# Conditioned block: convolution and state-space mixer, gated feed-forward, final norm

A Trainium2 kernel in raw Bass, and a series of changes to it. Each change is traced through the code, then its result is given.

The kernel runs a prologue and then two loops over blocks of 512 rows: the `mix` loop writes its result to the scratch `x2_d`, and the `ffn` loop reads that back and writes `out_d`. `pool` splits each weight chunk into a high and a low part for the matmuls of `pe`, whose results in eight PSUM banks are taken out by `act` and `dve`. `sp` loads weights, while `act` issues the row loads and stores as well as the activations. Step counters `tensor`, `scal` and `vec` order the compute engines against each other. DMAs have their own semaphores, among them four `x2_out[i]` for the stores into `x2_d` and `final_out` for the stores into `out_d`; in the passing kernel each of these starts with one increment from a memset of `pool`.

## The kernel

This version passes the check below. Parts that the changes do not touch are left out, as marked.

~~~python
from contextlib import ExitStack
import numpy as np
import concourse.bass as bass
from concourse import mybir
ALU = mybir.AluOpType
ACT = mybir.ActivationFunctionType
F32 = mybir.dt.float32
F32R = mybir.dt.float32r
BF16 = mybir.dt.bfloat16
I32 = mybir.dt.int32
P = 128
EPS = 1e-6
class Steps:
    def __init__(self, sem, phases):
        self.sem, self.at, self.base, self.per, self.names = sem, {}, {}, {}, {}
        total = 0
        for phase, times, segments in phases:
            n = 0
            names = []
            for seg, rep in segments:
                for j, name in enumerate(seg):
                    assert (phase, name) not in self.at, name
# ... lines 23 to 28 left out
    def step(self, phase, name):
        want = self.names[phase][self.next[phase]]
        assert want == name, f"{phase}: {name} where {want} stands"
        self.next[phase] += 1
        return self.sem, 1
    def after(self, phase, b, name, it=0):
        at, width = self.at[phase, name]
        return self.sem, self.base[phase] + at + b * self.per[phase] + it * width
    def before(self, phase, b, name, it=0):
        at, width = self.at[phase, name]
        round_ = self.per[phase] if it is None else width
        v = self.base[phase] + at - round_
        assert v >= 0, (phase, name, v)
        return self.sem, v + b * self.per[phase] + (0 if it is None else it * width)
    def start(self, phase, b):
        return self.sem, self.base[phase] + b * self.per[phase]
    def finished(self):
        for phase, n in self.next.items():
            assert n == len(self.names[phase]), (phase, self.names[phase][n])
def build(nc, x, c, w_ada, b_ada, norm1_g, w_in, conv_w, conv_b, conv_ln_g, conv_ln_b, conv_proj,
          ssm_a_re, ssm_a_im, ssm_b_re, ssm_b_im, ssm_c_re, ssm_c_im, ssm_d, ssm_log_dt, ssm_glu,
          w_out, norm2_g, w_ffn_in, w_ffn_out, final_g, out):
    SEQ, D = x.shape[1], x.shape[2]
    TAPS, CW = conv_w.shape[1], conv_w.shape[2]
    G, NST, HG = ssm_b_re.shape[1:]
    FF = w_ffn_out.shape[1]
    SW = G * HG
    TB = 512
    NB = SEQ // TB
    TT = TB // P
    KD = D // P
    KC = CW // P
    KS = SW // P
    KF = FF // P
    T = P // HG
    NC = TB // T
    GQ = 512 // NC
    NQ = G // GQ
    GT = P // HG
    HALO = TAPS - 1
    CH = 1024
    HALF = D // 2
    ADA = 3
    RAW, SPL = 3, 2
    assert 2 * NST == P and KC == 4 and KS == 4 and KD == 8 and NQ == 4 and x.shape[0] == 1
    assert KF % 2 == 0 and GT == T
    o_ssm, o_gl = 2 * CW, 2 * CW + SW
    MIX_CHUNKS = [("in", o_ssm + m * P) for m in range(KS)]
    for m in range(KC):
        MIX_CHUNKS += [("in", m * P), ("in", CW + m * P)]
    MIX_CHUNKS += [("in", o_gl + i * P) for i in range(2 * KD)]
    for p in range(KD // 2):
# ... lines 81 to 83 left out
    NMIX = len(MIX_CHUNKS)
    FI = KF // 2
    NFFN = 2 * KF + 2 * (KF // 2)
    assert NMIX % (RAW * SPL) == 0 and NFFN % (RAW * SPL) == 0
    x2_d = nc.dram_tensor("x2_scratch", (SEQ, D), F32).ap()
    us_d = nc.dram_tensor("us_scratch", (SW, T, NC), F32).ap()
    ys_d = nc.dram_tensor("ys_scratch", (SW, T, NC), F32).ap()
    wt_d = nc.dram_tensor("wt_scratch", (P, G, P), F32).ap()
    vk_d = nc.dram_tensor("vk_scratch", (P, G, 2, P), F32).ap()
# ... lines 93 to 100 left out
    with ExitStack() as ctx:
        cursor = [(nc.sbuf_base + 63) // 64 * 64]
        def place(name, shape, dtype=F32, at=None):
            size = int(np.prod(shape[1:])) * (2 if dtype == BF16 else 4)
            off = cursor[0] if at is None else at
            t = nc.alloc_sbuf_tensor_at(name, list(shape), dtype, offset=off)
            if at is None:
                cursor[0] = (off + size + 63) // 64 * 64
            return t
# ... lines 110 to 123 left out
        turn = place("turn", [P, P])
        mean_w = place("mean_w", [P, P])
        zero1 = place("zero1", [P, 1])
        eps1 = place("eps1", [P, 1])
        half_pi = place("half_pi", [P, 1])
        sign = place("sign", [P, 1])
        nsign = place("nsign", [P, 1])
# ... lines 131 to 141 left out
        cwt = place("cwt", [P, KC, TAPS])
        carry = place("carry", [P, G])
        ctmp = place("ctmp", [P, G])
        mag_t = place("mag_t", [P, G])
# ... lines 146 to 197 left out
        dvec = place("dvec", [HG, G])
        zrow = place("zrow", [HG, P])
        cbc = place("cbc", [P, KD, P])
        ddiag = place("ddiag", [HG, G, HG])
# ... lines 202 to 213 left out
        bank = [ctx.enter_context(nc.psum_tensor(f"bank{i}", [P, 512], F32)) for i in range(8)]
        Z, Q = [0, 1, 2, 3], [4, 5, 6, 7]
        def sem(name):
            return ctx.enter_context(nc.semaphore(name))
        R = range
# ... lines 219 to 223 left out
        GL = [0, 2, 5, 7]
# ... lines 225 to 246 left out
        ADA_KINDS = [0, 1, 2, 3, 4, 5]
# ... lines 248 to 266 left out
        CUT = [0, 7, 8, 26, TAPS]
# ... lines 268 to 293 left out
        def is_z(n):
            return n[0] in "uzh" or n[:2] in ("gl", "cp") or n[:2] in ("fg", "fu")
# ... lines 296 to 342 left out
        xr_in = [sem(f"xr_in{s}") for s in R(4)]
        x2_out = [sem(f"x2_out{s}") for s in R(4)]
        x3_in, final_out = sem("x3_in"), sem("final_out")
        vectors_in = sem("vectors_in")
        small_in = sem("small_in")
# ... lines 348 to 368 left out
        def chunk_used(phase, b, n, it=0):
            return tensor.after(phase, b, chunk_no[phase, n])
        block = ctx.enter_context(nc.Block())
        @block.vector
        def _(dve):
            v = nc.vector
            def link(ins, name=None):
                mark["n"] = mark.get("n", 0) + 1
                ins.then_inc(pro_v, 1)
                dve.wait_ge(pro_v, mark["n"])
                if name:
                    mark[name] = mark["n"]
            dve.wait_ge(consts, 9)
            TWO_PI = 2 * np.pi
            c1_ = float(np.float32(6.28125))
            c2_ = float(np.float32(TWO_PI - 6.28125))
            MAGIC = float(1.5 * 2 ** 23)
            PI_ = float(np.float32(3.1415925))
            def reduce_angle(dst, src, tmp):
                link(v.tensor_scalar(tmp, src, float(1 / TWO_PI), MAGIC, ALU.mult, ALU.add))
                link(v.tensor_scalar(tmp, tmp, MAGIC, None, ALU.subtract))
                link(v.scalar_tensor_tensor(out=dst, in0=tmp, scalar=-c1_, in1=src, op0=ALU.mult, op1=ALU.add))
                link(v.scalar_tensor_tensor(out=dst, in0=tmp, scalar=-c2_, in1=dst, op0=ALU.mult, op1=ALU.add))
                link(v.tensor_scalar(dst, dst, PI_, -PI_, ALU.min, ALU.max))
            def angles(table, tmp, angle, n, name):
                flat = lambda a: a.rearrange("p a b -> p (a b)")
                steps = iota_f[:, 0:n].unsqueeze(2).broadcast_to([P, n, G])
                link(v.tensor_tensor(table[:, 0, :, :], steps, angle.unsqueeze(1).broadcast_to([P, n, G]), ALU.mult))
                reduce_angle(flat(table[:, 0, :, :]), flat(table[:, 0, :, :]), flat(tmp[:, :, :]))
                x_ = flat(table[:, 0, :, :])
                link(v.scalar_tensor_tensor(out=flat(table[:, 1, :, :]), in0=x_, scalar=-1.0, in1=x_,
                                            op0=ALU.mult, op1=ALU.min), name)
            def wait_self(phase, b, name, it=0):
                dve.wait_ge(*vec.after(phase, b, name, it))
            def split(hi, lo, src, steps, phase, b, it=0):
                v.tensor_copy(hi, src).then_inc(*vec.step(phase, steps[0]))
                wait_self(phase, b, steps[0], it)
                v.tensor_tensor(lo, src, hi.bitcast(F32), ALU.subtract).then_inc(*vec.step(phase, steps[1]))
            def norm_scale(phase, b):
                dve.wait_ge(*scal.after(phase, b, "ns3"))
                v.tensor_scalar(ss[:], ss[:], 1.0 / D, EPS, ALU.mult, ALU.add).then_inc(*vec.step(phase, "nms"))
                dve.wait_ge(*scal.after(phase, b, "nsd"))
                v.reciprocal(rs[:], sd[:]).then_inc(*vec.step(phase, "nr"))
                wait_self(phase, b, "nr")
                for i in R(TT):
                    v.tensor_scalar(xs[:, i, :], xs[:, i, :], rs[:, i:i + 1], None, ALU.mult)\
                        .then_inc(*vec.step(phase, f"nx{i}"))
            def h_split(phase, b, k):
                dve.wait_ge(*scal.after(phase, b, f"h{k}"))
                split(h_hi[:, k, :], h_lo[:, k, :], tr[k % 4][:], hh(k), phase, b)
# ... lines 419 to 455 left out
            norm_scale("pro", 0)
            link(v.tensor_scalar(ph, th, float(T), None, ALU.mult))
            reduce_angle(ph, ph, t0)
            angles(karg, ktmp, ph, NC + 1, "kargs")
# ... lines 460 to 482 left out
            def by_h(a):
                return a.unsqueeze(2).broadcast_to([P, G, HG])
# ... lines 485 to 508 left out
            with dve.Fori(0, NB) as b:
# ... lines 510 to 526 left out
                def quarter(a, q, lo, hi_):
                    return a[:, q * GQ:(q + 1) * GQ, lo:hi_]
                def table(t, q, lo, hi_):
                    return t[:, lo:hi_, q * GQ:(q + 1) * GQ].rearrange("p k g -> p g k")
                def by_g(a):
                    return a.rearrange("p (g k) -> p g k", g=GQ)
# ... lines 533 to 539 left out
                for q in R(NQ):
                    wait_self("mix", b, f"Rc{q}")
                    v.tensor_tensor(quarter(wst, q, 1, NC + 1), quarter(wst, q, 1, NC + 1), by_g(dt_[q][:]),
                                    ALU.add).then_inc(*vec.step("mix", f"Rs{q}"))
                v.tensor_copy(wst[:, :, 0], carry[:]).then_inc(*vec.step("mix", "in"))
                for g in R(G):
                    if g == 0:
                        wait_self("mix", b, "in")
                    v.tensor_tensor_scan(wst[:, g, 1:], mag_t[:, g:g + 1].broadcast_to([P, NC]), wst[:, g, 1:],
                                         carry[:, g:g + 1], ALU.mult, ALU.add).then_inc(*vec.step("mix", f"sc{g}"))
                conv(1)
                for q in R(NQ):
# ... lines 552 to 557 left out
                v.tensor_tensor(ctmp[:], bank[plan["mix", "dc"]][:, 0:G], sin_t[:, NC, :], ALU.mult)\
                    .then_inc(*vec.step("mix", "dc1"))
                v.tensor_tensor(carry[:], wst[:, :, NC], cos_t[:, NC, :], ALU.mult).then_inc(*vec.step("mix", "dc2"))
                for q in R(NQ):
                    wait_self("mix", b, f"Dc{q}")
                    v.tensor_tensor(quarter(wst, q, 0, NC), quarter(wst, q, 0, NC), by_g(dt_[q][:]),
                                    ALU.subtract).then_inc(*vec.step("mix", f"Ds{q}"))
                wait_self("mix", b, "dc2")
                v.tensor_tensor(carry[:], carry[:], ctmp[:], ALU.subtract).then_inc(*vec.step("mix", "dc3"))
                conv(2)
                for m in R(KS):
# ... lines 569 to 631 left out
            with dve.Fori(0, NB) as b:
# ... lines 633 to 661 left out
                dve.wait_ge(*scal.after("ffn", b, f"fq{TT - 1}"))
                v.tensor_scalar(ss[:], ss[:], 1.0 / D, EPS, ALU.mult, ALU.add).then_inc(*vec.step("ffn", "fms"))
                dve.wait_ge(*scal.after("ffn", b, "fsd"))
                v.reciprocal(rs[:], sd[:]).then_inc(*vec.step("ffn", "fr"))
# ... lines 666 to 671 left out
        def _(act):
# ... lines 673 to 701 left out
            def load_xs(src, row):
                for i in R(TT):
                    act.dma_start(xs[:, i, :], src[bass.ds(row + i * P, P), :]).then_inc(xs_in, 16)
            def norm_stats(phase, b, n_loads):
                act.wait_ge(xs_in, n_loads)
                for i in R(TT):
                    if i:
                        act.wait_ge(*scal.after(phase, b, f"ns{i - 1}"))
                    s.activation(junk[:], xs[:, i, :], ACT.Square, accum_out=ss[:, i:i + 1])\
                        .then_inc(*scal.step(phase, f"ns{i}"))
                act.wait_ge(*vec.after(phase, b, "nms"))
                s.activation(sd[:], ss[:], ACT.Sqrt).then_inc(*scal.step(phase, "nsd"))
            def h_tile(phase, b, k, slot, which, free):
                act.wait_ge(*tensor.after(phase, b, f"h{k}"))
                if free:
                    act.wait_ge(*free)
                s.activation(tr[slot][:], bank[plan[phase, f"h{k}"]][:], ACT.Identity, scale=scale[which][:, k:k + 1],
                             bias=mod[:, 2 * which * KD + k:2 * which * KD + k + 1]).then_inc(*scal.step(phase, f"h{k}"))
# ... lines 720 to 730 left out
            s.activation(jexp[:], jexp[:], ACT.Exp).then_inc(*scal.step("pro", "ej"))
            s.activation(mag_t[:], sv[:, 4, :], ACT.Exp, scale=float(T)).then_inc(*scal.step("pro", "m8"))
            s.activation(jei[:], jarg[:, 0, :, :], ACT.Sin).then_inc(*scal.step("pro", "sj"))
            s.activation(jer[:], jarg[:, 1, :, :], ACT.Sin, bias=half_pi[:, 0:1]).then_inc(*scal.step("pro", "cj"))
            act.wait_ge(pro_v, mark["kargs"])
            s.activation(sin_t[:], karg[:, 0, :, :], ACT.Sin).then_inc(*scal.step("pro", "sk"))
            s.activation(cos_t[:], karg[:, 1, :, :], ACT.Sin, bias=half_pi[:, 0:1]).then_inc(*scal.step("pro", "ck"))
            act.wait_ge(pro_v, mark["scale0"])
            act.wait_ge(*scal.after("pro", 0, "ck"))
            for k in R(KD):
                h_tile("pro", 0, k, k % 4, 0, vec.after("pro", 0, f"hl{k - 4}") if k >= 4 else None)
            for n in R(8):
                act.wait_ge(*tensor.after("pro", 0, f"wt{n}"))
                s.activation(wm[:, 4 * n:4 * n + 4, :, :].rearrange("p g s h -> p (g s h)"), bank[n % 4][:], ACT.Copy)\
                    .then_inc(*scal.step("pro", f"wt{n}"))
            for n in R(8):
                act.wait_ge(*tensor.after("pro", 0, f"kk{n}"))
                s.activation(kst[:, 4 * n:4 * n + 4, :, :].rearrange("p g s h -> p (g s h)"), bank[n % 4][0:HG, :],
                             ACT.Copy).then_inc(*scal.step("pro", f"kk{n}"))
            act.wait_ge(*scal.after("pro", 0, "wt7"))
            act.dma_start(wt_d, wm[:].rearrange("p g s h -> p g (s h)")).then_inc(mat_out, 16)
            act.wait_ge(pro_v, mark["vm"])
            act.dma_start(vk_d[:, :, 0, :], vm[:, :, 1:, :].rearrange("p g s h -> p g (s h)")).then_inc(mat_out, 16)
            act.wait_ge(pro_v, mark["kst"])
            for t in R(T):
                rows = vk_d[t * HG:(t + 1) * HG, :, 1, :]
                act.dma_start(rows[:, :, t * HG:], kst[:, :, 0:T - t, :].rearrange("p g s h -> p g (s h)"))\
                    .then_inc(mat_out, 16)
                if t:
                    act.dma_start(rows[:, :, 0:t * HG],
                                  zrow[:, 0:t * HG].unsqueeze(1).broadcast_to([HG, G, t * HG])).then_inc(mat_out, 16)
            with act.Fori(0, NB) as b:
                for m in R(KS):
                    act.wait_ge(*tensor.after("mix", b, f"us{m}"))
                    s.activation(uz[:, m, :, :].rearrange("p s c -> p c s"),
                                 bank[plan["mix", f"us{m}"]][:].rearrange("p (c s) -> p c s", s=T), ACT.Copy)\
                        .then_inc(*scal.step("mix", f"us{m}"))
                    act.wait_ge(*scal.after("mix", b, f"us{m}"))
                    act.dma_start(us_d[m * P:(m + 1) * P], uz[:, m, :, :]).then_inc(uz_out, 16)
                act.wait_ge(uz_out, 64 * (b + 1))
                for t in R(T):
                    act.dma_start(u8[t * HG:(t + 1) * HG, :, :], us_d[:, t, :].rearrange("(g h) c -> h g c", h=HG))\
                        .then_inc(u8_in, 16)
                for m in R(KC):
                    act.wait_ge(*tensor.after("mix", b, f"ug{m}"))
                    s.activation(tr[m][:], bank[plan["mix", f"ug{m}"]][:], ACT.Sigmoid)\
                        .then_inc(*scal.step("mix", f"ug{m}"))
                for q in R(NQ):
                    act.wait_ge(*tensor.after("mix", b, f"S{q}"))
                    s.activation(wst[:, q * GQ:(q + 1) * GQ, 1:], bank[plan["mix", f"S{q}"]][:]
                                 .rearrange("p (g k) -> p g k", g=GQ), ACT.Copy).then_inc(*scal.step("mix", f"S{q}"))
                def gate(i):
                    act.wait_ge(*tensor.after("mix", b, f"gl{i}"))
                    dst = (sg_c if i < KD else sg_s)[:, i % KD, :]
                    s.activation(dst, bank[plan["mix", f"gl{i}"]][:], ACT.Sigmoid).then_inc(*scal.step("mix", f"gl{i}"))
                for i in R(GL[3]):
                    gate(i)
                for q in R(NQ):
                    act.wait_ge(*tensor.after("mix", b, f"Y{q}"))
                    s.activation(u8[:, q * GQ:(q + 1) * GQ, :], bank[plan["mix", f"Y{q}"]][:]
                                 .rearrange("p (g k) -> p g k", g=GQ), ACT.Copy).then_inc(*scal.step("mix", f"Y{q}"))
                    if q == NQ - 1:
                        act.wait_ge(*scal.after("mix", b, f"Y{q}"))
                        for t in R(T):
                            act.dma_start(ys_d[:, t, :].rearrange("(g h) c -> h g c", h=HG),
                                          u8[t * HG:(t + 1) * HG, :, :]).then_inc(y_out, 16)
                    gate(GL[3] + q)
                act.wait_ge(y_out, 16 * T * (b + 1))
                act.dma_start(yz[:], ys_d.rearrange("(m p) s c -> p m s c", p=P)).then_inc(yz_in, 16)
                load_xs(x_d, (b + 1) % NB * TB)
                for i in R(TT):
                    act.wait_ge(x2_out[i], 1 + 16 * 2 * b)
                    act.dma_start(xr[i][:], x_d[bass.ds(b * TB + i * P, P), 0:HALF]).then_inc(xr_in[i], 16)
                for i in R(GL[3] + NQ, 2 * KD - 2):
                    gate(i)
                act.wait_ge(yz_in, 16 * (b + 1))
                for m in R(KS):
                    s.activation(tr[m][:].rearrange("p (c s) -> p c s", s=T),
                                 yz[:, m, :, :].rearrange("p s c -> p c s"), ACT.Gelu_apprx_tanh)\
                        .then_inc(*scal.step("mix", f"ge{m}"))
                gate(2 * KD - 2)
                gate(2 * KD - 1)
                def gate_b(p):
                    for m in pair(p):
                        act.wait_ge(*tensor.after("mix", b, f"zb{m}"))
                        act.wait_ge(*vec.after("mix", b, f"ms{m - 2}" if p else f"ysl{m}"))
                        s.activation(tr[m % 2][:], bank[plan["mix", f"zb{m}"]][:], ACT.Sigmoid)\
                            .then_inc(*scal.step("mix", f"zb{m}"))
                gate_b(0)
                for m in R(KC):
                    act.wait_ge(*vec.after("mix", b, f"cen{m}"))
                    s.activation(sq[:, m, :], yc[:, m, :], ACT.Square).then_inc(*scal.step("mix", f"sq{m}"))
                gate_b(1)
                act.wait_ge(*tensor.after("mix", b, "ln2"))
                s.activation(dt_[2][:], bank[plan["mix", "ln2"]][:], ACT.Sqrt, bias=eps1[:, 0:1])\
                    .then_inc(*scal.step("mix", "lsd"))
                norm_stats("mix", b, 64 * (b + 2))
                for m in R(KC):
                    act.wait_ge(*vec.after("mix", b, f"nm{m}"))
                    act.wait_ge(*vec.after("mix", b, f"ysl{2 + m}" if m < 2 else f"ynl{m - 2}"))
                    s.activation(tr[2 + m % 2][:], yc[:, m, :], ACT.Silu, scale=cvec[:, 1, m:m + 1],
                                 bias=cvec[:, 2, m:m + 1]).then_inc(*scal.step("mix", f"si{m}"))
                    if m == 1:
                        gate_b(2)
                gate_b(3)
                for k in R(KD):
                    h_tile("mix", b, k, k % 4, 0,
                           vec.after("mix", b, f"hl{k - 4}" if k >= 4 else f"ms{6 + k}" if k < 2 else f"ynl{k}"))
                for f in R(2):
                    for i in R(TT):
                        act.wait_ge(*vec.after("mix", b, f"ob{f}{i}"))
                        act.dma_start(x2_d[bass.ds(b * TB + i * P, P), f * HALF:(f + 1) * HALF], xr[i][:])\
                            .then_inc(x2_out[i], 16)
                    if f == 0:
                        for i in R(TT):
                            act.wait_ge(x2_out[i], 1 + 16 * (2 * b + 1))
                            act.dma_start(xr[i][:], x_d[bass.ds(b * TB + i * P, P), HALF:]).then_inc(xr_in[i], 16)
            act.wait_ge(*tensor.after("mix", NB - 1, f"h{KD - 1}"))
            for i in R(TT):
                act.wait_ge(x2_out[i], 1 + 16 * 2)
            load_xs(x2_d, 0)
            norm_stats("mid", 0, 64 * (NB + 2))
            for k in R(KD):
                h_tile("mid", 0, k, k % 4, 1, vec.after("mid", 0, f"hl{k - 4}") if k >= 4 else
                       vec.after("mix", NB - 1, f"hl{KD - 1}"))
            for i in R(TT):
                act.wait_ge(x2_out[i], 1 + 16 * 2 * NB)
            act.dma_start(fgb[:], final_g.partition_broadcast(P)).then_inc(fg_in, 16)
            with act.Fori(0, NB) as b:
                act.wait_ge(final_out, 1 + 64 * b)
                act.dma_start(x3[:], x2_d[bass.ds(b * TB, TB), :].rearrange("(i p) d -> p i d", p=P))\
                    .then_inc(x3_in, 16)
                load_xs(x2_d, ((b + 1) % NB) * TB)
                with act.Fori(0, FI) as it:
                    for j in R(2):
                        act.wait_ge(*tensor.after("ffn", b, f"fg{j}", it))
                        act.wait_ge(*vec.before("ffn", b, f"fm{j}", it))
                        s.activation(tr[j][:], bank[plan["ffn", f"fg{j}"]][:], ACT.Silu)\
                            .then_inc(*scal.step("ffn", f"fs{j}"))
                norm_stats("ffn", b, 64 * (b + NB + 3))
                for k in R(KD):
                    h_tile("ffn", b, k, k % 4, 1, vec.after("ffn", b, f"hl{k - 4}") if k >= 4 else
                           vec.after("ffn", b, "fm1", FI - 1))
                for i in R(TT):
                    act.wait_ge(*vec.after("ffn", b, f"pb1{i}"))
                    act.wait_ge(*scal.after("ffn", b, f"fq{i - 1}" if i else "nsd"))
                    s.activation(junk[:], x3[:, i, :], ACT.Square, accum_out=ss[:, i:i + 1])\
                        .then_inc(*scal.step("ffn", f"fq{i}"))
                act.wait_ge(*vec.after("ffn", b, "fms"))
                s.activation(sd[:], ss[:], ACT.Sqrt).then_inc(*scal.step("ffn", "fsd"))
                for i in R(TT):
                    act.wait_ge(*vec.after("ffn", b, f"fx{i}"))
                    act.dma_start(out_d[bass.ds(b * TB + i * P, P), :], x3[:, i, :]).then_inc(final_out, 16)
            act.wait_ge(final_out, 1 + 64 * NB)
        @block.tensor
        def _(pe):
            t = nc.tensor
            pe.wait_ge(consts, 9)
            pe.wait_ge(vectors_in, mark["vectors"])
            for n, src in enumerate((nat_a, nat_v, nat_w)):
                rows = src.shape[0]
                t.transpose(bank[n][:, 0:rows], src[:], ident[0:rows, 0:rows]).then_inc(*tensor.step("pro", f"v{n}"))
            pe.wait_ge(small_in, mark["small"])
            for n in R(2):
                for j in R(4):
                    ins = t.transpose(bank[3 + n][:, j * P:(j + 1) * P], cx[:, n, j, :], ident[:])
                ins.then_inc(*tensor.step("pro", f"ct{n}"))
            def modulation(lo, hi):
                for n in R(lo, hi):
                    pe.wait_ge(ada_in[n % ADA], 16 * (n // ADA + 1))
                    if n >= 4:
                        pe.wait_ge(ada_done, n - 3)
                    dst, slab = bank[4 + n % 4], ada[n % ADA]
                    if ADA_KINDS[n // 4] in (2, 5):
                        for k in R(KD):
                            ins = t.matmul(dst[:, 0:256], cbc[:, k, :], slab[:, k, :], start=(k == 0),
                                           stop=(k == KD - 1))
                    else:
                        for j in R(2):
                            for k in R(KD):
                                ins = t.matmul(dst[:, j:j + 1], slab[:, k, j * P:(j + 1) * P], cact[:, k:k + 1],
                                               start=(k == 0), stop=(k == KD - 1))
                    ins.then_inc(*tensor.step("pro", f"ada{n}"))
            def transposes(phase, b, k, free=True):
                if free:
                    pe.wait_ge(*bank_free(phase, b, f"h{k}"))
                if k == 0:
                    pe.wait_ge(*vec.after(phase, b, f"nx{TT - 1}"))
                for i in R(TT):
                    ins = t.transpose(bank[plan[phase, f"h{k}"]][:, i * P:(i + 1) * P], xs[:, i, k * P:(k + 1) * P],
                                      ident[:])
                ins.then_inc(*tensor.step(phase, f"h{k}"))
            pe.wait_ge(pro_v, mark["cc"])
            pe.wait_ge(*scal.after("pro", 0, "cs"))
            modulation(0, 8)
            for k in R(KD):
                if k >= 4:
                    pe.wait_ge(*scal.after("pro", 0, f"h{k - 4}"))
                transposes("pro", 0, k, free=False)
            pe.wait_ge(pro_v, mark["cbc"])
            modulation(8, 16)
            pe.wait_ge(pro_v, mark["wm"])
            for n in R(8):
                pe.wait_ge(*scal.after("pro", 0, f"wt{n - 4}" if n >= 4 else f"h{4 + n}"))
                for j in R(4):
                    ins = t.transpose(bank[n % 4][:, j * P:(j + 1) * P],
                                      wm[:, 4 * n + j, :, :].rearrange("p s h -> p (s h)"), ident[:])
                ins.then_inc(*tensor.step("pro", f"wt{n}"))
            modulation(16, 24)
            pe.wait_ge(pro_v, mark["vm"])
            for n in R(8):
                pe.wait_ge(*scal.after("pro", 0, f"kk{n - 4}" if n >= 4 else f"wt{4 + n}"))
                for j in R(4):
                    g = 4 * n + j
# ... lines 945 to 949 left out
            def three(dst, wh, wl, xh, xl, first, last):
                t.matmul(dst, wh, xh, start=first, stop=False)
                t.matmul(dst, wh, xl, start=False, stop=False)
                return t.matmul(dst, wl, xh, start=False, stop=last)
            with pe.Fori(0, NB) as b:
                chunk = [0]
                def next_chunk():
                    chunk[0] += 1
                    pe.wait_ge(split_done, RAW + b * NMIX + chunk[0])
                    return (chunk[0] - 1) % SPL
                def layer(name, ws, first_col, width, kt, xh, xl):
                    pe.wait_ge(*bank_free("mix", b, name))
                    hi = w_hi[ws][:].rearrange("p (k n) -> p k n", n=width)
                    lo = w_lo[ws][:].rearrange("p (k n) -> p k n", n=width)
                    for k in R(kt):
                        ins = three(bank[plan["mix", name]][:], hi[:, k, first_col:first_col + P],
                                    lo[:, k, first_col:first_col + P], xh[:, k, :], xl[:, k, :], k == 0, k == kt - 1)
                    ins.then_inc(*tensor.step("mix", name))
                def gates(*tiles):
                    for i in tiles:
                        layer(f"gl{i}", next_chunk(), 0, P, KD, h_hi, h_lo)
                ssm_use = [0]
                def next_ssm():
                    n = ssm_use[0]
                    ssm_use[0] += 1
                    pe.wait_ge(ssm_in[n % 3], 16 * (4 * b + n // 3 + 1))
                    return ssm_m[n % 3]
# ... lines 977 to 990 left out
                def turned(name, q, lo):
                    pe.wait_ge(*bank_free("mix", b, name))
                    t.matmul(bank[plan["mix", name]][:], turn[:], wst[:, q * GQ:(q + 1) * GQ, lo:lo + NC],
                             start=True, stop=True).then_inc(*tensor.step("mix", name))
# ... lines 995 to 1018 left out
                def two_tiles(name, p, xh, xl):
                    slot = next_chunk()
                    for j in R(2):
                        layer(f"{name}{2 * p + j}", slot, j * P, 2 * P, KC, xh, xl)
                def mean(name, src):
                    pe.wait_ge(*bank_free("mix", b, name))
                    for m in R(KC):
                        ins = t.matmul(bank[plan["mix", name]][:], mean_w[:], src[:, m, :], start=(m == 0),
                                       stop=(m == KC - 1))
                    ins.then_inc(*tensor.step("mix", name))
# ... lines 1029 to 1076 left out
            pe.wait_ge(*vec.after("mid", 0, f"hl{KD - 1}"))
            with pe.Fori(0, NB) as b:
                with pe.Fori(0, FI) as it:
                    for n, name in enumerate(pe_loop):
                        pe.wait_ge(split_done, RAW + NB * NMIX + b * NFFN + it * 4 + n + 1)
                        pe.wait_ge(*bank_free("ffn", b, name, it))
                        ws = n % SPL
                        for k in R(KD):
                            cols = slice(k * P, (k + 1) * P)
                            ins = three(bank[plan["ffn", name]][:], w_hi[ws][:, cols], w_lo[ws][:, cols],
                                        h_hi[:, k, :], h_lo[:, k, :], k == 0, k == KD - 1)
                        ins.then_inc(*tensor.step("ffn", name))
                chunk = [2 * KF]
                def next_chunk():
                    chunk[0] += 1
                    pe.wait_ge(split_done, RAW + NB * NMIX + b * NFFN + chunk[0])
                    return (chunk[0] - 1) % SPL
                def next_h(f, j):
                    if f == 0 and 1 <= j <= KD:
                        transposes("ffn", b, j - 1)
                pe.wait_ge(*vec.after("ffn", b, "fl1", FI - 1))
                for f in R(2):
                    for j in R(KF // 2):
                        slot = next_chunk()
                        for kk in R(2):
                            k = 2 * j + kk
                            for i in R(TT):
                                if k == 0:
                                    pe.wait_ge(*bank_free("ffn", b, f"p{f}{i}"))
                                dst = bank[plan["ffn", f"p{f}{i}"]][:]
                                cols = slice(i * P, (i + 1) * P)
                                wcols = slice(kk * HALF, (kk + 1) * HALF)
                                t.matmul(dst, hid_hi[:, k, cols], w_hi[slot][:, wcols], start=(k == 0), stop=False)
                                t.matmul(dst, hid_lo[:, k, cols], w_hi[slot][:, wcols], start=False, stop=False)
                                ins = t.matmul(dst, hid_hi[:, k, cols], w_lo[slot][:, wcols], start=False,
                                               stop=(k == KF - 1))
                                if k == KF - 1:
                                    ins.then_inc(*tensor.step("ffn", f"p{f}{i}"))
                        if j < KF // 2 - 1:
                            ins.then_inc(*tensor.step("ffn", f"fc{f}_{j}"))
                        next_h(f, j)
                pe.wait_ge(*vec.after("ffn", b, f"hl{KD - 1}"))
                assert chunk[0] == NFFN
        @block.gpsimd
        def _(pool):
            g = nc.gpsimd
            g.memset(ident[:], 0.0).then_inc(consts, 1)
            g.memset(turn[:], 0.0).then_inc(consts, 1)
            pool.wait_ge(consts, 2)
            g.affine_select(out=ident[:], in_=ident[:], compare_op=ALU.not_equal, fill=1.0, base=0,
                            pattern=[[-1, P]], channel_multiplier=1).then_inc(consts, 1)
            g.affine_select(out=turn[:], in_=turn[:], compare_op=ALU.not_equal, fill=1.0, base=-NST,
                            pattern=[[-1, P]], channel_multiplier=1).then_inc(consts, 1)
            pool.wait_ge(consts, 4)
            g.affine_select(out=turn[:], in_=turn[:], compare_op=ALU.not_equal, fill=-1.0, base=NST,
                            pattern=[[-1, P]], channel_multiplier=1).then_inc(consts, 1)
            g.iota(iota_i[:], pattern=[[1, NC + 1]], base=0, channel_multiplier=0).then_inc(consts, 1)
            g.memset(sign[:], 1.0).then_inc(split_done, 1)
            g.memset(nsign[:], -1.0).then_inc(split_done, 1)
            g.memset(zero1[:], 0.0).then_inc(split_done, 1)
            g.memset(eps1[:], EPS).then_inc(x2_out[0], 1)
            g.memset(half_pi[:], float(np.pi / 2)).then_inc(x2_out[1], 1)
            g.memset(mean_w[:], 1.0 / CW).then_inc(x2_out[2], 1)
            g.memset(carry[:], 0.0).then_inc(x2_out[3], 1)
            g.memset(zrow[:], 0.0).then_inc(final_out, 1)
            g.memset(uc[:, :, 0:HALO], 0.0).then_inc(consts, 1)
            pool.wait_ge(consts, 7)
            g.memset(sign[0:NST, :], -1.0)
            g.memset(nsign[0:NST, :], 1.0).then_inc(consts, 1)
            g.tensor_copy(iota_f[:], iota_i[:]).then_inc(consts, 1)
            zeros = zero1[:, 0:1].broadcast_to([P, CH])
            with pool.Fori(0, NB) as b:
                for n in R(NMIX):
                    first = b * NMIX
                    pool.wait_ge(raw_in[n % RAW], 16 * (b * (NMIX // RAW) + n // RAW + 1))
                    if n >= SPL:
                        pool.wait_ge(*chunk_used("mix", b, n - SPL + 1))
                    else:
                        s_, v_ = tensor.before("mix", b, chunk_no["mix", NMIX - SPL + n + 1], None)
                        pool.wait_ge(s_, v_)
                    src, hi, lo = raw[n % RAW], w_hi[n % SPL], w_lo[n % SPL]
                    g.tensor_tensor(hi[:], src[:], zeros, ALU.add).then_inc(hi_done, 1)
                    pool.wait_ge(hi_done, first + n + 1)
                    g.tensor_tensor(lo[:], src[:], hi[:].bitcast(F32), ALU.subtract).then_inc(split_done, 1)
            with pool.Fori(0, NB) as b:
                for n in R(NFFN):
                    first = NB * NMIX + b * NFFN
                    pool.wait_ge(raw_in[n % RAW], 16 * (NB * NMIX // RAW + b * (NFFN // RAW) + n // RAW + 1))
                    m = n - SPL + 1
                    if m <= 0:
                        s_, v_ = tensor.before("ffn", b, chunk_no["ffn", NFFN + m], None)
                    elif m <= 2 * KF:
                        s_, v_ = tensor.after("ffn", b, pe_loop[(m - 1) % 4], (m - 1) // 4)
                    else:
                        s_, v_ = chunk_used("ffn", b, m)
                    pool.wait_ge(s_, v_)
                    src, hi, lo = raw[n % RAW], w_hi[n % SPL], w_lo[n % SPL]
                    g.tensor_tensor(hi[:], src[:], zeros, ALU.add).then_inc(hi_done, 1)
                    pool.wait_ge(hi_done, first + n + 1)
                    g.tensor_tensor(lo[:], src[:], hi[:].bitcast(F32), ALU.subtract).then_inc(split_done, 1)
        @block.sync
        def _(sp):
            for n in R(24):
                if n >= ADA:
                    sp.wait_ge(*tensor.after("pro", 0, f"ada{n - ADA}"))
                col = ADA_KINDS[n // 4] * D + n % 4 * 256
                sp.dma_start(ada[n % ADA][:], ada_d[:, :, col:col + 256]).then_inc(ada_in[n % ADA], 16)
            sp.wait_ge(*tensor.after("pro", 0, "ada23"))
            sp.wait_ge(ada_done, 24)
            def load(n, key, number):
                dst = raw[n % RAW]
                sp.wait_ge(split_done, number + 1)
                if key[0] == "in":
                    d, src = dst[:].rearrange("p (k n) -> p k n", n=P), win_d[:, :, key[1]:key[1] + P]
                elif key[0] in ("proj", "glu"):
                    d = dst[:].rearrange("p (k n) -> p k n", n=2 * P)
                    src = (proj_d if key[0] == "proj" else glu_d)[:, :, key[1]:key[1] + 2 * P]
                elif key[0] == "out":
                    d = dst[:].rearrange("p (k n) -> p k n", n=HALF)
                    src = wout_d[:, 2 * key[2]:2 * key[2] + 2, key[1] * HALF:(key[1] + 1) * HALF]
                elif key[0] == "fin":
                    d, src = dst[:].rearrange("p (k n) -> p k n", n=P), fin_d[:, :, key[1]:key[1] + P]
                else:
                    d = dst[:].rearrange("p (k n) -> p k n", n=HALF)
                    src = fout_d[:, 2 * key[2]:2 * key[2] + 2, key[1] * HALF:(key[1] + 1) * HALF]
                sp.dma_start(d, src).then_inc(raw_in[n % RAW], 16)
            with sp.Fori(0, NB) as b:
                ssm_user = [f"S{q}" for q in R(NQ)] + [f"Y{q}" for q in R(NQ) for _ in R(2)]
                sp.wait_ge(mat_out, 16 * (2 + 2 * T - 1))
                def load_ssm(n):
                    if n >= 3:
                        sp.wait_ge(*tensor.after("mix", b, ssm_user[n - 3]))
                    else:
                        sp.wait_ge(*tensor.start("mix", b))
                    if n < NQ:
                        src = wt_d[:, n * GQ:(n + 1) * GQ, :].rearrange("p g n -> p (g n)")
                    else:
                        m = n - NQ
                        src = vk_d[:, m * GQ // 2:(m + 1) * GQ // 2, :, :].rearrange("p g a n -> p (g a n)")
                    sp.dma_start(ssm_m[n % 3][:], src).then_inc(ssm_in[n % 3], 16)
                ahead = {8: [0, 1, 2], 13: [3, 4, 5], 20: [6, 7], 21: [8, 9], 22: [10, 11]}
                for n, key in enumerate(MIX_CHUNKS):
                    for m in ahead.get(n, []):
                        load_ssm(m)
                    load(n, key, b * NMIX + n)
            with sp.Fori(0, NB) as b:
                base = NB * NMIX + b * NFFN
                for n in R(2 * KF):
                    m, up = n // 2, n % 2
                    load(n, ("fin", up * FF + m * P), base + n)
                for n in R(2 * KF, NFFN):
                    f, j = divmod(n - 2 * KF, KF // 2)
                    load(n, ("fout", f, j), base + n)
        for s_ in (tensor, scal, vec):
            s_.finished()
INPUTS = ["x", "c", "w_ada", "b_ada", "norm1_g", "w_in", "conv_w", "conv_b", "conv_ln_g", "conv_ln_b",
          "conv_proj", "ssm_a_re", "ssm_a_im", "ssm_b_re", "ssm_b_im", "ssm_c_re", "ssm_c_im",
          "ssm_d", "ssm_log_dt", "ssm_glu", "w_out", "norm2_g", "w_ffn_in", "w_ffn_out", "final_g"]
def kernel(**inputs):
# ... lines 1236 to 1239 left out
    for name in INPUTS:
        a = np.ascontiguousarray(inputs[name])
        arrays[f"in_{name}"] = a
        args.append(nc.dram_tensor(f"in_{name}", a.shape, mybir.dt.from_np(a.dtype), kind="ExternalInput").ap())
    shape = inputs["x"].shape
    args.append(nc.dram_tensor("out_0", shape, F32, kind="ExternalOutput").ap())
# ... lines 1246 to 1249 left out
~~~

## The check

Each version is built for the chip and then run in the instruction-level simulator with its race detector on. The run must end, and the outputs must be finite and agree with the reference within bounds. A version can fail by a data race (a PSUM bank conflict among them), a semaphore race, a deadlock, NaN or inf, wrong values, a read of memory that it has not written, or a refusal by the build. The simulator fills memory that was never written with NaN and refuses most reads of bytes that still belong to an earlier tile.

## Change 1, to the kernel above

~~~diff
--- before.py
+++ after.py
@@ -799,7 +799,7 @@
                 act.dma_start(yz[:], ys_d.rearrange("(m p) s c -> p m s c", p=P)).then_inc(yz_in, 16)
                 load_xs(x_d, (b + 1) % NB * TB)
                 for i in R(TT):
-                    act.wait_ge(x2_out[i], 1 + 16 * 2 * b)
+                    act.wait_ge(x2_out[i], 16 * 2 * b)
                     act.dma_start(xr[i][:], x_d[bass.ds(b * TB + i * P, P), 0:HALF]).then_inc(xr_in[i], 16)
                 for i in R(GL[3] + NQ, 2 * KD - 2):
                     gate(i)
@@ -843,7 +843,7 @@
                             .then_inc(x2_out[i], 16)
                     if f == 0:
                         for i in R(TT):
-                            act.wait_ge(x2_out[i], 1 + 16 * (2 * b + 1))
+                            act.wait_ge(x2_out[i], 16 * (2 * b + 1))
                             act.dma_start(xr[i][:], x_d[bass.ds(b * TB + i * P, P), HALF:]).then_inc(xr_in[i], 16)
             act.wait_ge(*tensor.after("mix", NB - 1, f"h{KD - 1}"))
             for i in R(TT):
@@ -854,10 +854,10 @@
                 h_tile("mid", 0, k, k % 4, 1, vec.after("mid", 0, f"hl{k - 4}") if k >= 4 else
                        vec.after("mix", NB - 1, f"hl{KD - 1}"))
             for i in R(TT):
-                act.wait_ge(x2_out[i], 1 + 16 * 2 * NB)
+                act.wait_ge(x2_out[i], 16 * 2 * NB)
             act.dma_start(fgb[:], final_g.partition_broadcast(P)).then_inc(fg_in, 16)
             with act.Fori(0, NB) as b:
-                act.wait_ge(final_out, 1 + 64 * b)
+                act.wait_ge(final_out, 64 * b)
                 act.dma_start(x3[:], x2_d[bass.ds(b * TB, TB), :].rearrange("(i p) d -> p i d", p=P))\
                     .then_inc(x3_in, 16)
                 load_xs(x2_d, ((b + 1) % NB) * TB)
@@ -881,7 +881,7 @@
                 for i in R(TT):
                     act.wait_ge(*vec.after("ffn", b, f"fx{i}"))
                     act.dma_start(out_d[bass.ds(b * TB + i * P, P), :], x3[:, i, :]).then_inc(final_out, 16)
-            act.wait_ge(final_out, 1 + 64 * NB)
+            act.wait_ge(final_out, 64 * NB)
         @block.tensor
         def _(pe):
             t = nc.tensor
@@ -1134,11 +1134,11 @@
             g.memset(sign[:], 1.0).then_inc(split_done, 1)
             g.memset(nsign[:], -1.0).then_inc(split_done, 1)
             g.memset(zero1[:], 0.0).then_inc(split_done, 1)
-            g.memset(eps1[:], EPS).then_inc(x2_out[0], 1)
-            g.memset(half_pi[:], float(np.pi / 2)).then_inc(x2_out[1], 1)
-            g.memset(mean_w[:], 1.0 / CW).then_inc(x2_out[2], 1)
-            g.memset(carry[:], 0.0).then_inc(x2_out[3], 1)
-            g.memset(zrow[:], 0.0).then_inc(final_out, 1)
+            g.memset(eps1[:], EPS)
+            g.memset(half_pi[:], float(np.pi / 2))
+            g.memset(mean_w[:], 1.0 / CW)
+            g.memset(carry[:], 0.0)
+            g.memset(zrow[:], 0.0)
             g.memset(uc[:, :, 0:HALO], 0.0).then_inc(consts, 1)
             pool.wait_ge(consts, 7)
             g.memset(sign[0:NST, :], -1.0)
~~~

The change drops the increments of `x2_out` and `final_out` from five `pool` memsets and lowers by one every wait on those semaphores except `1 + 16 * 2` before `load_xs(x2_d, 0)`. Two things are to be checked: whether the readers of `half_pi`, `carry`, `mean_w`, `eps1` and `zrow` are still ordered behind those memsets, and whether the unaltered `x2_out[i]` wait can be met by the stores alone.

`consts` is raised nine times, always by `pool`; the last is the copy into `iota_f`, which stands behind all five memsets. By the Trainium skill (GPSIMD Engine Reference) a core starts an instruction after finishing its share of the one before, and an instruction completes when all eight cores are done. So 9 on `consts` covers the memsets. `dve` and `pe` wait for 9 first, which orders `carry` and `mean_w`. `act` reads `eps1` behind `ln2` of `pe` and `zrow` behind `mark["kst"]` of `dve`. Its `half_pi` reads, for `jer` and `cos_t`, precede its first wait on `x2_out`, so the dropped increment never ordered them.

The stores add 32 per block to each `x2_out[i]`. `x.shape` is not printed, but `carry` is handed between blocks and `16 * 2 * NB` is waited for separately, so `NB` is taken to be at least two. In block 1 `act` passes `16 * (2 * b + 1)`, which is 48, before its reload. The wait for 33 after the loop is therefore already met, and both stores of block 0 are complete. The lowered waits equal the stores' full counts.

Verdict: it passes the check.

Result: the version passed the check.

## Change 2, to the kernel above

~~~diff
--- before.py
+++ after.py
@@ -854,10 +854,10 @@
                 h_tile("mid", 0, k, k % 4, 1, vec.after("mid", 0, f"hl{k - 4}") if k >= 4 else
                        vec.after("mix", NB - 1, f"hl{KD - 1}"))
             for i in R(TT):
-                act.wait_ge(x2_out[i], 1 + 16 * 2 * NB)
+                act.wait_ge(x2_out[i], 16 * 2 * NB)
             act.dma_start(fgb[:], final_g.partition_broadcast(P)).then_inc(fg_in, 16)
             with act.Fori(0, NB) as b:
-                act.wait_ge(final_out, 1 + 64 * b)
+                act.wait_ge(final_out, 64 * b)
                 act.dma_start(x3[:], x2_d[bass.ds(b * TB, TB), :].rearrange("(i p) d -> p i d", p=P))\
                     .then_inc(x3_in, 16)
                 load_xs(x2_d, ((b + 1) % NB) * TB)
~~~

The change lowers by one the wait on each `x2_out[i]` before the `fgb` load and the `final_out` wait that opens each `ffn` block, keeping the memset increments. Two things are to be checked: whether `64 * b` on `final_out` proves the previous block's stores have finished reading `x3`, and whether `16 * 2 * NB` on `x2_out[i]` proves all of `x2_d` is written before later loads read it.

The four stores of an `ffn` block read `x3[:, i, :]` and add 16 each to `final_out`, which already holds 1 from the memset of `zrow`. After block 0 the full value is 65. Block 1 opens with the wait at `64 * b`, which is 64: the memset's 1 and 63 of the stores' 64. The increments come singly from independent DMA engines, so any of the four stores may still lack one engine's share.

The stores are the last lines of the loop body and this wait is the first, so `act` waits for nothing between the last store and this wait. The next line loads `x3` again while a store may still be reading it. The wait can be met part-way through all four stores, a semaphore race.

The `x2_out[i]` wait is also one short of its total. Before it, however, `act` issues `load_xs(x2_d, 0)` on the same queue, and `norm_stats` waits for those 128-row loads on `xs_in`. Their increments, one per engine over 16 engines, are strongly ordered behind every earlier write of that engine, so the stores into `x2_d` have landed. The break is at `final_out`.

Verdict: it fails with a semaphore race.

Result: the version failed with a semaphore race.

~~~text
SemaphoreRace: Activation (I-7846) waits for semaphore $125 final_out >= 64, which can be met part-way through Activation (I-2773) (incremented it to 17), Activation (I-2783) (incremented it to 33), Activation (I-2793) (incremented it to 49), Activation (I-2803) (incremented it to 65): on hardware the wait may pass before all of it has landed.
~~~

## Change 3, on top of change 1

~~~diff
--- before.py
+++ after.py
@@ -847,7 +847,7 @@
                             act.dma_start(xr[i][:], x_d[bass.ds(b * TB + i * P, P), HALF:]).then_inc(xr_in[i], 16)
             act.wait_ge(*tensor.after("mix", NB - 1, f"h{KD - 1}"))
             for i in R(TT):
-                act.wait_ge(x2_out[i], 1 + 16 * 2)
+                act.wait_ge(x2_out[i], 16 * 2)
             load_xs(x2_d, 0)
             norm_stats("mid", 0, 64 * (NB + 2))
             for k in R(KD):
~~~

The change lowers the wait on each `x2_out[i]` before `load_xs(x2_d, 0)` from `1 + 16 * 2` to `16 * 2`, in a version where only the stores increment that semaphore. Two things are to be checked: whether 32 on `x2_out[i]` means both halves of the first block's rows are in `x2_d`, and whether stores of later blocks can stand in for missing increments of those two.

In the version it starts from, each `x2_out[i]` is raised only by the stores into `x2_d`, 16 apiece. Block 0 issues two for each `i`: columns `0:HALF` with `f` at 0 and the other half with `f` at 1, both on rows `i * P` to `i * P + 127`. Their full counts sum to exactly 32. `load_xs(x2_d, 0)` reads those four row groups in full width, after all four waits. So 32 made up of these two stores means that every part of both has landed.

The third store on `x2_out[i]` is the first of block 1. In `act` it stands behind `act.wait_ge(x2_out[i], 16 * 2 * b)`, which is 32 when `b` is 1. `act` cannot issue it until the first two stores are complete, so no later increment can fill a gap in the first 32. With a single block there would be no third store at all. Later blocks write rows from `b * TB` on and leave rows 0 to 511 alone. The load reads finished data.

Verdict: it passes the check.

Result: the version passed the check.

## Change 4, to the kernel above

~~~diff
--- before.py
+++ after.py
@@ -843,7 +843,7 @@
                             .then_inc(x2_out[i], 16)
                     if f == 0:
                         for i in R(TT):
-                            act.wait_ge(x2_out[i], 1 + 16 * (2 * b + 1))
+                            act.wait_ge(x2_out[i], 16 * (2 * b + 1))
                             act.dma_start(xr[i][:], x_d[bass.ds(b * TB + i * P, P), HALF:]).then_inc(xr_in[i], 16)
             act.wait_ge(*tensor.after("mix", NB - 1, f"h{KD - 1}"))
             for i in R(TT):
~~~

The change lowers the wait on `x2_out[i]` before the second-half reload of `xr[i]` from `1 + 16 * (2 * b + 1)` to `16 * (2 * b + 1)`, keeping the memset increments. Two things are to be checked: whether the lowered count is reached only after the first-half store has finished reading `xr[i]`, and whether any other wait orders that store before the reload.

`x2_out[i]` holds 1 from its memset, and `act` has proved that with `1 + 16 * 2 * b` earlier in block 0. The first-half store then reads `xr[i]` and adds 16, so its full value is 17. The lowered wait asks for `16 * (2 * b + 1)`, which is 16: the 1 and fifteen of the store's sixteen increments. A 128-row store is spread over 16 DMA engines that finish independently, each adding 1. The wait can be met while one engine, with its eight rows, has not finished reading `xr[i]`. Already for `x2_out[0]` in block 0 it can be met part-way through the store.

Between the store of `xr[0]` and its reload `act` passes the `vec` counts `ob01`, `ob02` and `ob03`. These are steps of `dve` for the other tiles, whereas the store reports its landing on `x2_out[0]`. The stores of the other tiles raise other semaphores and are not yet waited for. The reload from `x_d` is thus issued without proof that the store has finished reading. This is a semaphore race.

Verdict: it fails with a semaphore race.

Result: the version failed with a semaphore race.

~~~text
SemaphoreRace: Activation (I-7841) waits for semaphore $120 x2_out0 >= 16, which can be met part-way through Activation (I-2465) (incremented it to 17): on hardware the wait may pass before all of it has landed.
~~~
